# A change to a kernel

A Trainium2 kernel in raw Bass. Each change is traced through the code before it is run; then its result is given, and at the end why.

## The inputs

From the reference program:

~~~python
D_MODEL = 2048
BATCH = 1
SEQ = 256
DEPTH = 2
D_FOURIER = D_MODEL // 2
FOURIER_GROUPS = 8
FOURIER_GROUP_DIM = D_FOURIER // FOURIER_GROUPS
V_HEAD_DIM = 128
D_ATTN = D_MODEL // 2
N_HEADS = D_ATTN // V_HEAD_DIM
QK_NOPE_DIM = 128
QK_ROPE_DIM = 64
QK_HEAD_DIM = QK_NOPE_DIM + QK_ROPE_DIM
Q_LORA_RANK = D_MODEL // 4
KV_LORA_RANK = D_MODEL // 8
D_MIX = D_FOURIER + D_ATTN
IN_SPLITS = (D_FOURIER, D_FOURIER, Q_LORA_RANK, KV_LORA_RANK, QK_ROPE_DIM, D_ATTN)
D_IN = sum(IN_SPLITS)
ROPE_THETA = 10000.0
Q_BLOCK = 128
NORM_EPS = 1e-6
DEEPNORM_ALPHA = (2 * DEPTH) ** 0.25
DEEPNORM_BETA = (8 * DEPTH) ** -0.25
EPS = 1e-6
POOL_WINDOWS = (2, 4, 8, 16)
POOL_GROUPS = len(POOL_WINDOWS)
POOL_WIDTH = D_MODEL // 2
POOL_GC = POOL_WIDTH // POOL_GROUPS
DSA_HEADS = 16
DSA_HEAD_DIM = 64
DSA_WIDTH = DSA_HEADS * DSA_HEAD_DIM
IDX_HEADS = 16
IDX_DIM = 64
DSA_MAX_TOPK = 256
SWA_Q_HEADS = 32
SWA_KV_HEADS = 4
SWA_HEAD_DIM = 64
SWA_WIDTH = SWA_Q_HEADS * SWA_HEAD_DIM
def setup_inputs(seed=0):
    out = dict(first_inputs(seed))
    for name, value in second_inputs(seed + 1).items():
        if name != "x":
            out[name + "_2"] = value
    return out
def setup_inputs(seed=0):
    import zlib
    import numpy as np
    out = dict(_drawn_inputs(seed))
    spreads = {}
    factors = {'b_ada': 4.751,
     'q_norm': 8.0,
     'w_q_b': 3.031,
     'kv_norm': 8.0,
     'even_norm_2': 3.85,
     'even_pool_scale_2': 8.0,
     'even_q_gain_2': 8.0,
     'even_k_gain_2': 8.0,
     'odd_norm_2': 8.0,
     'odd_q_gain_2': 8.0,
     'odd_k_gain_2': 8.0,
     'odd_sinks_2': 34.63}
    for name, (base, spread) in spreads.items():
        noise = np.random.default_rng([zlib.crc32(name.encode()), seed]).standard_normal(out[name].shape)
        drawn = base * np.exp(spread * noise) if base else spread * noise
        out[name] = jnp.asarray(drawn.astype(out[name].dtype))
    for name, factor in factors.items():
        out[name] = (out[name] * factor).astype(out[name].dtype)
    return out
~~~

## The kernel

This version passes the check below. Parts that the changes do not touch are left out, as marked.

~~~python
import math
from collections import Counter
from contextlib import ExitStack
import numpy as np
import concourse.bass as bass
from concourse import mybir
F32 = mybir.dt.float32
F32R = mybir.dt.float32r
I32 = mybir.dt.int32
ALU = mybir.AluOpType
ACT = mybir.ActivationFunctionType
AX = mybir.AxisListType
D = 2048
S = 256
KT = D // 128
# ... lines 16 to 20 left out
SC = 1.0 / math.sqrt(192.0)
NSTG = 5
# ... lines 23 to 32 left out
PLACE = dict(qn=16, kvn=24, ps=28, en=36, on=52, even_q_gain_2=68, even_k_gain_2=69, odd_q_gain_2=70, odd_k_gain_2=71)
NV = 72
class Free:
    def __init__(self, bufs):
        self.free = [(b, ()) for b in bufs]
    def get(self):
        return self.free.pop(0)
    def put(self, b, *signals):
        self.free.append((b, signals))
class Plan:
    def __init__(self):
# ... lines 44 to 46 left out
        self.jobs = []
        self.banks = Free([0, 1])
# ... lines 49 to 52 left out
        self.stgs = Free(range(NSTG))
        self.accs = Free([0, 1])
# ... lines 55 to 60 left out
        self.h = [None] * KT
        self.z = [None] * KT
        self.y = [None] * KT
        self.half = {}
        self.x = {}
        self.mod = {}
# ... lines 67 to 72 left out
    def tick(self, name, by=1):
        self.count[name] += by
        return (name, self.count[name])
    def step(self, kind, **s):
        self.order.append((kind, s))
        return s
# ... lines 79 to 83 left out
    def start(self, gen):
        self.queued.append(gen)
    def round(self):
        while self.queued and len(self.active) < WINDOW:
            self.active.append(self.queued.pop(0))
# ... lines 89 to 96 left out
    def take(self, bufs):
        while not bufs.free:
            yield
        return bufs.get()
    def now(self, bufs):
        while not bufs.free:
            self.round()
        return bufs.get()
# ... lines 105 to 110 left out
    def prep(self, job):
        slot, free = self.stgs.get()
        job["slot"] = slot
        ld = self.tick(f"landed{slot}", 16 * len(job["src"]))
        job["ld"] = ld
        self.step("load", slot=slot, src=job["src"], free=free)
        if job["mode"] == "split":
            hi, hfree = self.his.get()
            lo, lfree = self.los.get()
            job["hi"], job["lo"] = hi, lo
            a, b = self.tick("hi"), self.tick("lo")
            self.step("split", slot=slot, n=job["n"], hi=hi, lo=lo, ld=ld, hfree=hfree, lfree=lfree, hi_done=a)
            self.stgs.put(slot, b)
            job["split"] = b
        elif job["mode"] == "ada":
            job["dve"](job)
    def run(self):
        n = len(self.jobs)
        for i in range(n + AHEAD):
            if i < n:
                self.prep(self.jobs[i])
            if i >= AHEAD:
                j = self.jobs[i - AHEAD]
                if j.get("pre"):
                    j["pre"]()
                if j.get("mm"):
# ... lines 137 to 143 stand in the diff
        g = {}
        n = sum(c[2] for c in cols)
        for q in range(8):
            src, at = [], 0
            for (w, c0, m) in cols:
                src.append((at, m, w, 2 * q, c0))
                at += m
            def body(job, q=q):
                if q == 0:
                    g["pair"], g["free"] = self.pairs.get()
                tok = self.tick("mm")
                self.step("mm", q=q, pair=g["pair"], free=g["free"] if q == 0 else (), split=job["split"],
                          hi=job["hi"], lo=job["lo"], units=units, h=[self.h[2 * q], self.h[2 * q + 1]])
                self.his.put(job["hi"], tok)
                self.los.put(job["lo"], tok)
                g["mm"] = tok
                self.mm_last = tok
            def done():
                free = post(g["pair"], g["mm"])
# ... lines 163 to 166 left out
            self.jobs.append(dict(mode="split", src=src, n=n, mm=body, pre=pre if q == 0 else late if q == 3 else None,
                                  post=done if q == 7 else None))
    def direct(self, nk, src, units, base, post, Tk, pre=None):
        g = {}
        nq = nk // 2
        for q in range(nq):
            def body(job, q=q):
                free = ()
                if q == 0:
                    g["pair"], free = self.pairs.get()
                tok = self.tick("mm")
                self.step("direct", q=q, nk=nk, pair=g["pair"], free=free, ld=job["ld"], lat=Tk["lat"], slot=job["slot"],
                          units=units, base=base)
                self.stgs.put(job["slot"], tok)
                g["mm"] = tok
            def done():
                free = post(g["pair"], g["mm"])
                self.pair_put(g["pair"], *free)
            self.jobs.append(dict(mode="raw", src=src(q), n=src(q)[0][1], mm=body, pre=pre if q == 0 else None,
                                  post=done if q == nq - 1 else None))
    def ada(self, l, c0, n):
        st, out = {}, []
        per = 1024 // n
        for q in range(KT // per):
            def body(job, q=q):
                free = ()
                if q == 0:
                    st["a"], free = self.accs.get()
                    st["t"] = [None, None]
                prev = list(st["t"])
                for i in range(per):
                    st["t"][i] = self.tick("ada")
                self.step("ada", slot=job["slot"], per=per, n=n, q=q, a=st["a"], free=free, prev=prev, ld=job["ld"])
                self.stgs.put(job["slot"], st["t"][per - 1])
            def fin():
                f = c0 // 128
                acc = st["t"][per - 1]
                mm = None
                if c0 < 2 * D:
                    b, fr = self.now(self.banks)
                    mm = self.tick("ada_mm")
                    u = self.tick("mod")
                    self.step("ada_col", bank=b, free=fr, n=n, per=per, a=st["a"], acc=acc, mm=mm, f=f, o=48 * l + f,
                              add=c0 >= D, mod_free=self.mod_free)
                    for g in range(n // 512):
                        self.mod[l, c0 // 512 + g] = u
                    self.banks.put(b, u)
                else:
                    for g in range(n // 512):
                        b, fr = self.now(self.banks)
                        mm, u = self.tick("ada_mm"), self.tick("gate_row")
                        gg = c0 // 512 + g - 8
                        self.step("ada_row", bank=b, free=fr, n=n, per=per, a=st["a"], acc=acc, mm=mm, g=g, gg=gg,
                                  r=48 * l + f + 4 * g, gate_free=self.gate_free[gg])
                        self.gate[gg] = u
                        self.banks.put(b, u)
# ... lines 223 to 228 stand in the diff
            b, fr = self.now(self.banks)
            mm = self.tick("tr_mm")
            i, ifree = self.now(self.tmps)
            a, hh, c = self.tick("tr_even" if q % 2 == 0 else "tr_odd"), self.tick("h_hi"), self.tick("h_lo")
            need = [t for k in (2 * q, 2 * q + 1) for t in (self.mod[l, 4 + k // 4], self.mod[l, k // 4])] if how == "mod" else []
            self.step("trans", q=q, how=how, bank=b, free=fr, src=toks, mm=mm, tmp=i, tfree=ifree, need=need, aff=a,
                      hh=hh, h_free=self.h_free)
            self.banks.put(b, a)
# ... lines 237 to 243 left out
    def mod_h(self, l, toks, qs=range(8)):
        self.transposed("mod", l, toks, qs)
        self.mod_free = self.h[KT - 1]
# ... lines 247 to 251 left out
    def post_norm(self, l):
        s = dict(l=l, ln=self.ln, x=self.x[1, 3], mv=self.small(4), v=self.small(2), y=self.small(2), t=self.small(2), tmp=[])
# ... lines 254 to 256 left out
        if l == 1:
            for t in range(2):
                for g in range(4):
                    i, ifree = self.now(self.tmps)
                    sq = self.tick("sumsq")
                    s["tmp"].append((i, ifree))
# ... lines 263 to 267 left out
    def gate_post(self, blocks):
        def post(pair, mm):
            if blocks[-1] == KT - 1:
# ... lines 271 to 273 left out
        def gate(pair, mm):
            free = []
            for j in range(2):
                b0 = blocks[2 * j]
                self.drain(lambda: self.z[b0] is not None and self.z[b0 + 1] is not None)
                i, ifree = self.now(self.tmps)
                th, pr, y = self.tick("gate_tanh"), self.tick("gate_in"), self.tick("gate_y")
                self.step("gate", b0=b0, tmp=i, tfree=ifree, pair=pair, j=j, mm=mm, th=th, pr=pr, z=[self.z[b0], self.z[b0 + 1]])
                free.append(pr)
# ... lines 283 to 285 left out
        return post
# ... lines 287 to 293 left out
    def y_rest(self):
# ... lines 295 to 298 left out
        for k in range(KT):
            self.z[k] = None
    def out_post(self, l, g):
        def post(pair, mm):
            free = []
            for t in range(2):
                a = self.tick("out_in")
                free.append(a)
                s = dict(l=l, g=g, t=t, pair=pair, mm=mm)
                if l < 2:
                    i, ifree = self.now(self.tmps)
                    x, st = self.tick("out_x"), self.tick("out_stat")
# ... lines 311 to 313 left out
                    self.x[t, g] = st
                elif l == 2:
                    i, ifree = self.now(self.tmps)
# ... lines 317 to 324 left out
        return post
# ... lines 326 to 334 left out
    def mla(self, l):
# ... lines 336 to 341 left out
        def raw_post(first, n):
            def post(pair, mm):
# ... lines 344 to 398 left out
        def u_post(j):
            def post(pair, mm):
# ... lines 401 to 442 left out
        def q_post(g):
            def post(pair, mm):
# ... lines 445 to 458 left out
        def kv_post(g):
            def post(pair, mm):
# ... lines 461 to 517 left out
        b, fr = yield from self.take(self.banks)
        mm = self.tick("sm_mm")
# ... lines 520 to 536 left out
        b, fr = yield from self.take(self.banks)
        mm = self.tick("smt_mm")
# ... lines 539 to 547 left out
        b, fr = yield from self.take(self.banks)
        mm = self.tick("sv_mm")
# ... lines 550 to 559 left out
        b, fr = yield from self.take(self.banks)
        mm = None
# ... lines 562 to 584 left out
    def k_norm(self, parts, sq, raw, gq, gk, Tk, second=False):
# ... lines 586 to 614 left out
    def even(self):
# ... lines 616 to 623 left out
        def iq_post(j):
            def post(pair, mm):
# ... lines 626 to 676 left out
        def q_post(j):
            def post(pair, mm):
# ... lines 679 to 681 left out
                self.step("iq_out", pair=pair, mm=mm, dst=Q2 + 4 * j * S, free=tuple(arf), sig="q2_out")
                return [a]
            return post
        for j in range(2):
            self.group([(w, 2048 + j * 512, 512)], A4, q_post(j))
        def p_post(j):
            def post(pair, mm):
                free = [x for f in self.accs.free for x in f[1]]
# ... lines 690 to 695 left out
            return post
# ... lines 697 to 716 left out
        for j in range(2):
            self.group([(w, j * 512, 512)], B2, p_post(j), pre=q_rinv if j == 0 else None)
# ... lines 719 to 723 left out
    def odd(self):
# ... lines 725 to 746 left out
        def q_post(j):
            def post(pair, mm):
# ... lines 749 to 751 left out
                self.step("iq_out", pair=pair, mm=mm, dst=IQ + 4 * j * S, free=tuple(arf), sig="q3_out")
# ... lines 753 to 755 left out
            return post
# ... lines 757 to 766 left out
    def interleave(self, n0, extra, n1, some):
        body = self.jobs[n0:]
        del self.jobs[n0:]
        out, e = [], 0
        for i, j in enumerate(body):
            due = some * (i + 1) / n1 if i < n1 else some + (len(extra) - some) * (i + 1 - n1) / (len(body) - n1)
            while e < len(extra) and e < due:
                out.append(extra[e])
                e += 1
            out.append(j)
        out += extra[e:]
        self.jobs.extend(out)
    def lead(self, pre, layer):
        n = len(self.jobs)
        begin = layer()
        def both():
            pre()
            begin()
        self.jobs[n]["pre"] = both
        return n
    def whole(self):
        self.banks.get()
        self.banks.put(0, ("ca", 1))
        begin0 = self.mla(0)
        first, rest = self.jobs[0:24], self.jobs[24:]
        del self.jobs[:]
# ... lines 793 to 799 stand in the diff
            if not held:
                self.jobs.extend(more)
            if q == 4:
                break
            def pre0(q=q):
                self.mod_h(0, tk0, (2 * q, 2 * q + 1))
                if q == 0:
                    begin0()
                if q == 3:
                    self.zw = self.h[KT - 1]
            first[2 * q]["pre"] = pre0
            held = [first[8 * g + 2 * q + i] for g in range(3) for i in range(2)]
        def setup_bias():
            b, fr = self.banks.get()
            self.step("bias", bank=b, free=fr)
            self.banks.put(b, self.tick("bias"))
        def setup():
            b1, f1 = self.banks.get()
            self.banks.put(b1, self.tick("vec"))
            b2, f2 = self.banks.get()
            self.banks.put(b2, self.tick("buckets"))
            b3, f3 = self.banks.get()
            self.banks.put(b3, self.tick("angle"))
# ... lines 823 to 829 stand in the diff
        ex = []
        for c0 in (2 * D, 2 * D + 1024):
            ex += self.ada(0, c0, 1024)
        for c0 in (0, 1024, D, D + 1024):
            ex += self.ada(1, c0, 1024)
        self.interleave(n0, ex, 52, 74)
        def pre1():
            tk, _, _ = self.post_norm(0)
            t2 = self.ln_to_h(tk[1])
            self.mod_h(1, t2)
            self.zw = self.h[KT - 1]
# ... lines 841 to 843 left out
        for c0 in (2 * D, 2 * D + 1024):
            ex += self.ada(1, c0, 1024)
        self.interleave(n1 + 4, ex, 72, 32)
        def pre2():
            tk, ss, st = self.post_norm(1)
            self.rms_to_h(st, ss, "en")
            self.zw = self.h[KT - 1]
        self.lead(pre2, self.even)
        self.w_out(2, "even_w_out")
        def pre3():
# ... lines 854 to 856 left out
            self.zw = self.h[KT - 1]
# ... lines 858 to 862 left out
def unit(kind, bk, off, c0, n=128, t=0):
    return dict(kind=kind, bk=bk, off=off, c0=c0, n=n, t=t)
# ... lines 865 to 868 left out
class Queue:
    def __init__(self, eng):
        self.eng, self.passed = eng, {}
    def wait_ge(self, signal):
        if signal is None:
            return
        name, v = signal
        if self.passed.get(name, 0) < v:
            self.passed[name] = v
            self.eng.wait_ge(SEM[name], v)
    def wait_all(self, signals):
        for s in signals:
            self.wait_ge(s)
SEM = {}
def build(nc, A):
    with ExitStack() as ctx:
        def sb(name, shape, dt=F32):
            return ctx.enter_context(nc.sbuf_tensor(name, shape, dt))
# ... lines 887 to 893 stand in the diff
            SEM[n] = ctx.enter_context(nc.semaphore(n))
        stg = [sb(f"stg{i}", [128, 2, 512]) for i in range(NSTG)]
        whi = [sb(f"whi{i}", [128, 2, 512], F32R) for i in range(NSPLIT)]
        wlo = [sb(f"wlo{i}", [128, 2, 512], F32R) for i in range(NSPLIT)]
        X = sb("X", [128, 2, D])
        Hh = sb("Hh", [128, KT, S], F32R)
        Hl = sb("Hl", [128, KT, S], F32R)
        Z = sb("Z", [128, KT, S])
        GT = sb("GT", [128, D])
        AC = sb("AC", [128, D])
# ... lines 904 to 909 stand in the diff
        SWP = sb("SWP", [128, 128])
        HLF = sb("HLF", [128, 192])
        TRI = sb("TRI", [128, 128])
        COS = sb("COS", [128, S])
        SIN = sb("SIN", [128, S])
        CSS = sb("CSS", [128, 2, 256])
        CF = sb("CF", [128, 2, 128])
        ROWS = sb("ROWS", [80, 128])
        VEC = sb("VEC", [128, 80])
        BRW = sb("BRW", [96, 128])
        BCL = sb("BCL", [128, 96])
        CA = sb("CA", [128, 16])
        MOD = sb("MOD", [128, 32])
        IB = sb("IB", [128, 3])
        INVF, BLK = IB[:, 0:1], IB[:, 1:3]
# ... lines 925 to 932 left out
        scr = nc.dram_tensor("r_scratch", [32, 384], F32, kind="Internal").ap()
# ... lines 934 to 949 left out
        def acc_of(s, i):
            return AC[:, s["a"] * 1024 + i * s["n"]:s["a"] * 1024 + (i + 1) * s["n"]]
        def staged(s, i):
            t = stg[s["slot"]]
            return t[:, i, :] if s["per"] == 2 else t[:, :, :].rearrange("p k n -> p (k n)")
        def pbuf(i):
            return RX[:, 0:512] if i == 2 else ar(PP + 512 * i, 512)
        def rbuf(i):
            return RX[:, 384 * (i - 2):384 * (i - 1)] if i > 1 else ar(RR + 384 * i, 384)
# ... lines 959 to 971 left out
        def upper(h):
            return slice(64 * (h % 2), 64 * (h % 2) + 64)
        const, vec, rope_tab = ("const_landed", 144), ("vec", 1), ("rope_tab", 2)
        c_in = ("c_landed", 32)
        def sync(e):
# ... lines 977 to 981 left out
            for kind, s in plan.order:
                if kind == "load":
                    slot = s["slot"]
                    q.wait_all(s["free"])
                    for (at, n, w, k, c0) in s["src"]:
                        if n <= 512:
                            dst = stg[slot][:, :, at:at + n]
                            src = weights[w][k * 128:(k + 2) * 128, c0:c0 + n].rearrange("(k p) n -> p k n", p=128)
                        else:
                            dst = stg[slot][:, :, :].rearrange("p k n -> p (k n)")
                            src = weights[w][k * 128:(k + 1) * 128, c0:c0 + n]
                        e.dma_start(dst, src).then_inc(SEM[f"landed{slot}"], 16)
            q.wait_ge(("out_landed", 128))
            q.wait_ge(("scr_landed", 16))
        def gpsimd(e):
            q = Queue(e)
            e.dma_start(BRW[:, :], A["b_ada"].rearrange("l (b p) -> (l b) p", p=128)).then_inc(SEM["brw_landed"], 16)
            for dst, src in (
# ... lines 1000 to 1002 left out
                    (AR[0:32, 0:384], cst[0:32, 4224:4608]), (ONE[:, :], cst[:, 4608:4736])):
                e.dma_start(dst, src).then_inc(SEM["const_landed"], 16)
            for place, n, src in (("qn", 8, A["q_norm"]), ("kvn", 4, A["kv_norm"]), ("ps", 8, A["even_pool_scale_2"]),
                                  ("en", 16, A["even_norm_2"]), ("on", 16, A["odd_norm_2"])):
                at = PLACE[place]
                e.dma_start(ROWS[at:at + n, :], src.rearrange("l (b p) -> (l b) p", p=128)).then_inc(SEM["rows_landed"], 16)
            for name in ("even_q_gain_2", "even_k_gain_2", "odd_q_gain_2", "odd_k_gain_2"):
                at = PLACE[name]
                for h in range(2):
                    src = cst[0:1, 4608:4672] if name.startswith("even") and h == 0 else A[name]
                    e.dma_start(ROWS[at:at + 1, 64 * h:64 * h + 64], src).then_inc(SEM["rows_landed"], 16)
# ... lines 1014 to 1016 left out
            def toeplitz(dst, h0, n):
                src = bass.AP(scr.tensor, h0 * 384, [[1, 128], [384, n], [1, 256]])
                e.dma_start(dst.rearrange("p (h j) -> p h j", h=n), src).then_inc(SEM["toep_landed"], 16)
            for kind, s in plan.order:
                if kind == "setup":
                    q.wait_ge(("buckets", 1))
                    e.dma_start(scr, AR[0:32, 896:1280]).then_inc(SEM["scr_landed"], 16)
# ... lines 1024 to 1027 left out
                elif kind == "ln_load":
                    q.wait_ge(s["scores"])
                    for o, v in ((0, A["ln_g"]), (D, A["ln_b"])):
                        src = bass.AP(v.tensor, s["l"] * D, [[0, 128], [1, D]])
                        e.dma_start(ar(o, D), src).then_inc(SEM["ln_landed"], 16)
                elif kind == "even_begin":
# ... lines 1034 to 1038 left out
                    q.wait_ge(("scr_landed", 16))
                    toeplitz(ar(T0, 4096), 0, 16)
                elif kind == "odd_begin":
# ... lines 1042 to 1047 left out
                    for h in range(32):
# ... lines 1049 to 1051 left out
                        e.tensor_tensor(t, t, ar(WM, 256), ALU.add).then_inc(SEM["toep_masked"], 1)
                elif kind == "out" and s["l"] == 3:
                    t, cs = s["t"], slice(s["g"] * 512, (s["g"] + 1) * 512)
                    q.wait_ge(s["done"])
                    e.dma_start(A["out"][0, t * 128:(t + 1) * 128, cs], X[:, t, cs]).then_inc(SEM["out_landed"], 16)
        def tensor(e):
            q = Queue(e)
            q.wait_ge(c_in)
            e.transpose(PB[0][:, 0:16], ROWS[0:16, :], IDN[0:16, 0:16]).then_inc(SEM["c_mm"], 1)
            def mm(out, l, r, start, stop):
                return e.matmul(out, l, r, start=start, stop=stop, skip_group_check=True)
            for kind, s in plan.order:
                if "bank" in s and kind != "setup":
                    B = PB[s["bank"]]
                if kind == "mm":
                    q.wait_all(s["free"])
                    q.wait_ge(s["split"])
                    H, L = whi[s["hi"]], wlo[s["lo"]]
                    ins = None
                    for kk in range(2):
# ... lines 1072 to 1074 left out
                        for u in s["units"]:
                            b = PM[2 * s["pair"] + u["bk"]]
                            first = k == 0 and u["bk"] not in opened
                            opened.add(u["bk"])
                            wh, wl = (W[:, kk, u["c0"]:u["c0"] + u["n"]] for W in (H, L))
                            if u["kind"] == "A":
# ... lines 1081 to 1083 left out
                                ins = mm(out, wl, Hh[:, k, :], False, k == KT - 1)
                            else:
                                out = b[:, u["off"]:u["off"] + u["n"]]
                                tk = slice(u["t"] * 128, u["t"] * 128 + 128)
                                mm(out, Hh[:, k, tk], wh, first, False)
                                mm(out, Hh[:, k, tk], wl, False, False)
                                ins = mm(out, Hl[:, k, tk], wh, False, k == KT - 1)
                    ins.then_inc(SEM["mm"], 1)
                elif kind == "direct":
                    q.wait_all(s["free"])
                    q.wait_ge(s["ld"])
                    q.wait_ge(s["lat"])
                    W = stg[s["slot"]]
                    ins = None
                    for kk in range(2):
                        k = 2 * s["q"] + kk
                        opened = set()
                        for u in s["units"]:
                            b = PM[2 * s["pair"] + u["bk"]]
                            first = k == 0 and u["bk"] not in opened
                            opened.add(u["bk"])
                            x = ar(LAT + (s["base"] + k) * S, S)
                            a = W[:, kk, u["c0"]:u["c0"] + 128]
                            if u["kind"] == "A":
                                ins = mm(b[:, u["off"]:u["off"] + S], a, x, first, k == s["nk"] - 1)
                            else:
                                a = bass.AP(a.tensor, a.offset, [list(a.ap[0]), [256, 2], [1, 128]])
# ... lines 1111 to 1116 stand in the diff
                    q.wait_ge(const)
                    nb, per = s["n"] // 128, s["per"]
                    for j in range(nb):
                        for m in range(per):
                            ins = mm(B[:, j:j + 1], acc_of(s, m)[:, j * 128:(j + 1) * 128], ONE[:, 0:1],
                                     j == 0 and m == 0, m == per - 1)
                    ins.then_inc(SEM["ada_mm"], 1)
                elif kind == "ada_row":
                    q.wait_all(s["free"])
                    q.wait_ge(s["acc"])
                    q.wait_ge(const)
                    g = s["g"]
                    for m in range(s["per"]):
                        mm(B[:, :], ONE[:, :], acc_of(s, m)[:, g * 512:(g + 1) * 512], m == 0, False)
# ... lines 1131 to 1134 left out
                    ins.then_inc(SEM["ada_mm"], 1)
                elif kind == "bias":
# ... lines 1137 to 1140 left out
                elif kind == "setup":
# ... lines 1142 to 1144 left out
                    e.transpose(b1[:, 0:NV], ROWS[0:NV, :], IDN[0:NV, 0:NV]).then_inc(SEM["set_mm"], 1)
                    q.wait_all(s["free"][1])
                    q.wait_ge(("rel_landed", 32))
                    q.wait_ge(const)
                    e.matmul(b2[0:32, 0:384], AR[0:32, 384:416], AR[0:32, 0:384], start=True, stop=True).then_inc(SEM["set_mm"], 1)
                    q.wait_all(s["free"][2])
                    q.wait_ge(("rope_arg", 1))
                    e.matmul(b3[:, 0:S], ONE[0:1, :], AR[0:1, 1280:1536], start=True, stop=True).then_inc(SEM["set_mm"], 1)
                elif kind == "trans":
                    q.wait_all(s["free"])
                    q.wait_ge(c_in)
                    for kk in range(2):
                        for t in range(2):
                            k = 2 * s["q"] + kk
                            q.wait_ge(s["src"][t])
# ... lines 1160 to 1162 left out
                elif kind == "rope_mm":
                    q.wait_ge(s["x"])
                    q.wait_ge(const)
                    q.wait_all(s["free"])
                    e.matmul(B[:, 0:S], ROT[:, :], ar(s["dst"], S), start=True, stop=True).then_inc(SEM["rope_mm"], 1)
                elif kind == "lat_sum":
                    q.wait_all(s["free"])
                    q.wait_ge(const)
                    n = 0
                    for (first, nb, col) in ((0, 4, 0), (4, 2, 2)):
                        for t in range(2):
                            for k in range(nb):
                                q.wait_ge(s["sq"][first + k])
                                ins = mm(B[:, col + t:col + t + 1], ar(SQ + (first + k) * S + t * 128, 128), ONE[:, 0:1],
# ... lines 1177 to 1179 left out
                elif kind == "lat_bc":
                    q.wait_ge(s["d"])
                    e.matmul(B[:, :], ONE[:, :], TMP[s["tmp"]][:, :], start=True, stop=True).then_inc(SEM["lat_bc"], 1)
                elif kind == "fs_mm":
                    q.wait_ge(s["u"])
                    q.wait_all(s["free"])
                    q.wait_ge(const)
# ... lines 1187 to 1189 left out
                elif kind == "fc_mm":
                    q.wait_ge(s["fs"])
                    q.wait_all(s["free"])
                    T = pbuf(s["buf"])
                    for t, o in enumerate((slice(0, 129), slice(129, 256))):
# ... lines 1195 to 1266 left out
                elif kind == "qsum":
                    q.wait_ge(s["a"])
                    q.wait_ge(const)
                    q.wait_all(s["free"])
                    k, nb = s["k"], s["nb"]
                    for t in range(2):
                        o = t * 2 * nb + 2 * k
                        ins = mm(B[:, o:o + 2], ar(SQ2 + s["buf"] * 512 + t * 128, 128), BLK, k == 0 and t == 0, k == nb - 1 and t == 1)
# ... lines 1275 to 1302 left out
                elif kind == "kn_sum":
                    q.wait_ge(s["sq"])
                    q.wait_ge(const)
                    q.wait_all(s["free"])
                    for t in range(2):
                        ins = mm(B[:, 2 * t:2 * t + 2], ar(SQ2 + s["so"] + t * 128, 128), BLK, t == 0, True)
# ... lines 1309 to 1318 left out
        def scalar(e):
            q = Queue(e)
            q.wait_ge(("c_mm", 1))
            e.activation(CA[:, :], PB[0][:, 0:16], ACT.Tanh, scale=0.5).then_inc(SEM["c_tanh"], 1)
            def act(out, x, f=ACT.Copy, **k):
                return e.activation(out, x, f, **k)
            for kind, s in plan.order:
                if "bank" in s and kind != "setup":
                    B = PB[s["bank"]]
                if "pair" in s:
                    P0, P1 = PM[2 * s["pair"]], PM[2 * s["pair"] + 1]
                if kind == "split":
                    q.wait_ge(s["ld"])
# ... lines 1332 to 1337 stand in the diff
                    gg = s["gg"]
                    act(GT[:, gg * 512:(gg + 1) * 512], B[:, :]).then_inc(SEM["gate_row"], 1)
                elif kind == "setup":
                    for n, T in enumerate((SIN, COS)):
                        q.wait_ge(("rope_arg", 2 + n))
                        act(T[:, :], T[:, :], ACT.Sin).then_inc(SEM["rope_tab"], 1)
                elif kind == "trans":
                    if s["q"] % 2:
# ... lines 1346 to 1348 left out
                        for kk in range(2):
                            k = 2 * s["q"] + kk
                            out, pin = TMP[s["tmp"]][:, kk * S:(kk + 1) * S], B[:, kk * S:(kk + 1) * S]
                            if s["how"] == "mod":
                                ins = act(out, pin, ACT.Identity, bias=MOD[:, k:k + 1], scale=MOD[:, 16 + k:17 + k])
# ... lines 1354 to 1361 left out
                elif kind == "ln":
# ... lines 1363 to 1365 left out
                    act(XN[:, 1, :], X[:, 1, :], ACT.Identity, bias=sm(s["nb"], 1), scale=sm(y, 1)).then_inc(SEM["xn1"], 1)
# ... lines 1367 to 1382 left out
                elif kind == "y_split":
                    sl = slice(2 * s["q"], 2 * s["q"] + 2)
# ... lines 1385 to 1393 left out
                elif kind == "raw_out":
                    q.wait_ge(s["raw"])
# ... lines 1396 to 1431 left out
                elif kind == "exp":
                    q.wait_ge(s["nmx"])
                    q.wait_all(s["bfree"])
                    for t in range(2):
                        ins = act(pbuf(s["buf"])[:, t * S:(t + 1) * S], B[:, t * S:(t + 1) * S], ACT.Exp,
                                  bias=sm(s["nm"] + t, 1), scale=SC, accum_out=sm(s["ss"] + t, 1))
# ... lines 1438 to 1446 left out
                elif kind == "sm_exp":
                    q.wait_ge(s["nmx"])
                    L = rbuf(s["buf"])
                    for (o, n, t) in ((0, 128, 0), (128, 256, 1)):
                        ins = act(L[:, o:o + n], L[:, o:o + n], ACT.Exp, bias=sm(s["nm"] + t, 1), accum_out=sm(s["ss"] + t, 1))
                    if s["layer"] == "odd":
                        h = s["h"]
                        ins = act(sm(s["es"], 2), sm(s["nm"], 2), ACT.Exp, bias=SNK[:, h:h + 1])
# ... lines 1455 to 1463 left out
                elif kind == "qsq":
                    q.wait_ge(s["q"])
                    q.wait_all(s["bfree"])
                    act(ar(SQ2 + s["buf"] * 512, S), ar(s["src"], S), ACT.Square).then_inc(SEM["qsq"], 1)
                elif kind == "iq_out":
                    q.wait_ge(s["mm"])
                    q.wait_all(s["free"])
                    for m in range(2):
                        act(ar(s["dst"] + 2 * m * S, 512), (P0, P1)[m][:, :]).then_inc(SEM[s["sig"]], 1)
# ... lines 1473 to 1482 left out
                elif kind == "p_out":
                    q.wait_ge(s["mm"])
                    q.wait_all(s["free"])
                    dst = AC[:, s["j"] * 1024:(s["j"] + 1) * 1024].rearrange("p (g t n) -> p g t n", g=2, t=2)
                    for t in range(2):
                        ins = act(dst[:, :, t, :], (P0, P1)[t][:, :].rearrange("p (g n) -> p g n", g=2))
# ... lines 1489 to 1506 left out
        def vector(e):
            q = Queue(e)
            own = [0]
            def seen(ins):
                own[0] += 1
                ins.then_inc(SEM["ve"], 1)
                return ("ve", own[0])
            def stt(out, in0, scalar, in1, op0, op1):
                return e.scalar_tensor_tensor(out=out, in0=in0, scalar=scalar, in1=in1, op0=op0, op1=op1)
            def rsqrt(v, y, t, ready, last="ve"):
                q.wait_ge(ready)
                a = seen(e.tensor_scalar(y.bitcast(I32), v.bitcast(I32), -0.5, 1597463007.0, ALU.mult, ALU.add))
                for i in range(3):
                    q.wait_ge(a)
                    a = seen(e.tensor_tensor(t, y, y, ALU.mult))
                    q.wait_ge(a)
                    a = seen(stt(t, t, -0.5, v, ALU.mult, ALU.mult))
                    q.wait_ge(a)
                    ins = stt(y, t, 1.5, y, ALU.add, ALU.mult)
                    if i == 2 and last != "ve":
                        ins.then_inc(SEM[last], 1)
# ... lines 1528 to 1537 stand in the diff
                e.tensor_copy(VEC[:, 0:NV], b1[:, 0:NV]).then_inc(SEM["vec"], 1)
                q.wait_ge(("pos_landed", 16))
                e.tensor_copy(AR[0:1, 1280:1536], AR[0:1, 512:768].bitcast(I32)).then_inc(SEM["rope_arg"], 1)
                q.wait_ge(("set_mm", 2))
                e.tensor_copy(AR[0:32, 896:1280], b2[0:32, 0:384]).then_inc(SEM["buckets"], 1)
                q.wait_ge(("set_mm", 3))
                q.wait_ge(const)
                e.tensor_scalar(ar(1536, S), b3[:, 0:S], INVF, None, ALU.mult).then_inc(SEM["angle"], 1)
                MAGIC = 12582912.0
                C1, C2 = 6.28125, 0.0019340515136718750
                C3 = 2 * math.pi - C1 - C2
                for n, (dst, shift) in enumerate(((SIN, 0.0), (COS, 0.25))):
                    q.wait_ge(("angle", 1))
                    a = seen(e.tensor_scalar(ar(2048, S), ar(1536, S), 1 / (2 * math.pi), shift, ALU.mult, ALU.add))
                    q.wait_ge(a)
                    a = seen(e.tensor_scalar(ar(2048, S), ar(2048, S), MAGIC, MAGIC, ALU.add, ALU.subtract))
                    q.wait_ge(a)
                    a = seen(stt(ar(2304, S), ar(2048, S), -C1, ar(1536, S), ALU.mult, ALU.add))
                    for c in (C2, C3):
                        q.wait_ge(a)
                        a = seen(stt(ar(2304, S), ar(2048, S), -c, ar(2304, S), ALU.mult, ALU.add))
                    q.wait_ge(a)
                    a = seen(e.tensor_scalar(dst[:, :], ar(2304, S), 2 * math.pi * shift, 3.1415925, ALU.add, ALU.min))
                    q.wait_ge(a)
                    e.tensor_scalar(dst[:, :], dst[:, :], -3.1415925, None, ALU.max).then_inc(SEM["rope_arg"], 1)
            def meanvar(s, last, ready):
                mv, v = sm(s["mv"], 4), sm(s["v"], 2)
                q.wait_ge(ready)
                for t in range(2):
                    a = seen(e.bn_aggr(mv[:, 2 * t:2 * t + 2], STA[:, t, :, :]))
                q.wait_ge(a)
                a = seen(e.tensor_scalar(v, mv[:, 1::2], EPS, None, ALU.add))
                return rsqrt(v, sm(s["y"], 2), sm(s["t"], 2), a, last)
            for kind, s in plan.order:
                if "bank" in s and kind != "setup":
# ... lines 1573 to 1575 left out
                if kind == "split":
                    n = s["n"]
                    q.wait_ge(s["hi_done"])
                    q.wait_ge(s["ld"])
                    q.wait_all(s["lfree"])
                    e.tensor_tensor(wlo[s["lo"]][:, :, 0:n], stg[s["slot"]][:, :, 0:n], whi[s["hi"]][:, :, 0:n].bitcast(F32),
                                    ALU.subtract).then_inc(SEM["lo"], 1)
                elif kind == "ada":
                    q.wait_ge(s["ld"])
                    q.wait_ge(("ca", 1))
                    q.wait_all(s["free"])
                    for i in range(s["per"]):
                        k = s["per"] * s["q"] + i
                        if s["q"] == 0:
                            ins = e.tensor_scalar(acc_of(s, i), staged(s, i), CA[:, k:k + 1], None, ALU.mult)
                        else:
# ... lines 1592 to 1597 stand in the diff
                    q.wait_ge(s["mm"])
                    q.wait_ge(("bias", 1))
                    q.wait_ge(s["mod_free"])
                    ins = e.tensor_tensor(dst, B[:, 0:nb], BCL[:, o:o + nb], ALU.add)
                    if s["add"]:
                        q.wait_ge(seen(ins))
                        ins = e.tensor_scalar(dst, dst, 1.0, None, ALU.add)
                    ins.then_inc(SEM["mod"], 1)
                elif kind == "bias":
                    q.wait_ge(("bias_mm", 1))
                    e.tensor_copy(BCL[:, :], B[:, 0:96]).then_inc(SEM["bias"], 1)
                elif kind == "setup":
                    setup(s)
                elif kind == "trans":
                    T = TMP[s["tmp"]]
                    if s["q"] % 2 == 0:
# ... lines 1614 to 1616 left out
                        for kk in range(2):
                            k = 2 * s["q"] + kk
                            out, pin = T[:, kk * S:(kk + 1) * S], B[:, kk * S:(kk + 1) * S]
                            if s["how"] == "mod":
                                ins = e.tensor_scalar(out, pin, MOD[:, 16 + k:17 + k], MOD[:, k:k + 1], ALU.mult, ALU.add)
# ... lines 1622 to 1626 left out
                    sl = slice(2 * s["q"], 2 * s["q"] + 2)
# ... lines 1628 to 1631 left out
                elif kind == "ln":
                    q.wait_ge(s["x"])
                    for t in range(2):
                        for g in range(4):
                            a = seen(e.bn_stats(STA[:, t, g, :], X[:, t, g * 512:(g + 1) * 512]))
# ... lines 1637 to 1642 left out
                elif kind == "rms":
# ... lines 1644 to 1646 left out
                    a = seen(e.tensor_reduce(v, two(ss), AX.X, ALU.add))
                    q.wait_ge(a)
                    a = seen(e.tensor_scalar(v, v, 1.0 / D, EPS, ALU.mult, ALU.add))
# ... lines 1650 to 1653 left out
                elif kind == "post_norm":
# ... lines 1655 to 1657 left out
                    for t in range(2):
                        q.wait_ge(a)
                        b = seen(stt(X[:, t, :], X[:, t, :], mv[:, 2 * t:2 * t + 1], ar(0, D), ALU.subtract, ALU.mult))
                        q.wait_ge(b)
                        stt(X[:, t, :], X[:, t, :], y[:, t:t + 1], ar(D, D), ALU.mult, ALU.add).then_inc(SEM["post_norm"], 1)
                elif kind == "gate":
# ... lines 1664 to 1666 left out
                    stt(T[:, :], T[:, :], 1.0, pb[:, :], ALU.add, ALU.mult).then_inc(SEM["gate_in"], 1)
# ... lines 1668 to 1670 left out
                elif kind == "y_split":
                    sl = slice(2 * s["q"], 2 * s["q"] + 2)
# ... lines 1673 to 1676 left out
                elif kind == "out":
# ... lines 1678 to 1680 left out
                    if s["l"] < 2:
                        T = TMP[s["tmp"]]
# ... lines 1683 to 1687 left out
                        stt(x, x, ALPHA, T[:, :], ALU.mult, ALU.add).then_inc(SEM["out_x"], 1)
                        q.wait_ge(s["sum"])
                        e.bn_stats(STA[:, t, g, :], x).then_inc(SEM["out_stat"], 1)
                    else:
                        e.tensor_tensor(x, pb[:, :], x, ALU.add).then_inc(SEM["out_in"], 1)
                elif kind == "raw_out":
# ... lines 1694 to 1696 left out
                    e.tensor_copy(ar(RAW + s["o"], S), (P0, P1)[b // 2][:, (b % 2) * S:(b % 2 + 1) * S]).then_inc(SEM["raw"], 1)
                elif kind == "rope":
                    T, dst = TMP[s["tmp"]], ar(s["dst"], S)
                    q.wait_ge(s["mm"])
                    q.wait_ge(rope_tab)
                    q.wait_all(s["tfree"])
                    e.tensor_tensor(T[:, 0:S], B[:, 0:S], SIN[:, :], ALU.mult).then_inc(SEM["rope_sin"], 1)
                    a = seen(e.tensor_tensor(dst, dst, COS[:, :], ALU.mult))
                    q.wait_ge(s["sin"])
                    q.wait_ge(a)
                    e.tensor_tensor(dst, dst, T[:, 0:S], ALU.add).then_inc(SEM["rope"], 1)
                elif kind == "lat_y":
                    v = sm(s["v"], 4)
                    q.wait_ge(s["mm"])
                    seen(e.tensor_scalar(v[:, 0:2], B[:, 0:2], 1.0 / 512, EPS, ALU.mult, ALU.add))
                    a = seen(e.tensor_scalar(v[:, 2:4], B[:, 2:4], 1.0 / 256, EPS, ALU.mult, ALU.add))
                    rsqrt(v, sm(s["y"], 4), sm(s["t"], 4), a, "lat_y")
                elif kind == "lat_diag":
                    y = sm(s["y"], 4)
                    q.wait_ge(s["ry"])
                    q.wait_ge(const)
# ... lines 1718 to 1721 left out
                elif kind == "lat":
                    q.wait_ge(s["mm"])
                    q.wait_ge(vec)
                    for k in range(6):
                        g = PLACE["qn"] + 4 * s["l"] + k if k < 4 else PLACE["kvn"] + 2 * s["l"] + k - 4
                        o = 0 if k < 4 else S
                        q.wait_ge(s["raw"][k])
                        ins = stt(ar(LAT + k * S, S), ar(RAW + k * S, S), VEC[:, g:g + 1], B[:, o:o + S], ALU.mult, ALU.mult)
                    ins.then_inc(SEM["lat"], 1)
                elif kind == "fw":
# ... lines 1732 to 1735 left out
                    e.tensor_tensor(Z[:, g, 1:128], Z[:, g, 1:128], B[:, 129:256], ALU.add).then_inc(SEM["fw_z"], 1)
# ... lines 1737 to 1799 left out
                elif kind == "rinv_in":
                    n, v = s["n"], s["v"]
                    q.wait_ge(s["mm"])
                    e.tensor_scalar(RIW[:, v:v + n], B[:, 0:n], 1.0 / 64, EPS, ALU.mult, ALU.add).then_inc(SEM["rinv_in"], 1)
# ... lines 1804 to 1810 left out
                elif kind == "kn_diag":
# ... lines 1812 to 1819 left out
                    q.wait_ge(const)
# ... lines 1821 to 1824 left out
                elif kind == "kn":
                    k, g1, g2 = ar(s["ko"], S), s["g1"], s["g2"]
                    q.wait_ge(s["mm"])
                    q.wait_ge(s["raw"])
# ... lines 1829 to 1855 left out
                elif kind == "top_tri":
                    q.wait_ge(s["last"])
                    q.wait_ge(const)
# ... lines 1859 to 1868 left out
                elif kind == "mask":
# ... lines 1870 to 1873 left out
                    e.tensor_tensor(ar(MSK + 256, 128), ar(MSK + 256, 128), TRI[:, :], ALU.add).then_inc(SEM["mask"], 1)
# ... lines 1875 to 1964 left out
~~~

## The check

Each version is built for the chip and then run in the instruction-level simulator with its race detector on. The run must end, and the outputs must be finite and agree with the reference within bounds. A version can fail by a data race, a semaphore race, a deadlock, NaN or inf, wrong values, a read of memory that it has not written, or a refusal by the build. The simulator fills memory that was never written with NaN and refuses most reads of bytes that still belong to an earlier tile.

## Change 1, to the kernel above

~~~diff
--- before.py
+++ after.py
@@ -137,7 +137,7 @@
                     j["mm"](j)
                 if j.get("post"):
                     j["post"]()
-                if j["mode"] != "ada":
+                if j["mode"] in ("split", "raw"):
                     self.round()
                     self.round()
     def group(self, cols, units, post, pre=None, late=None):
@@ -223,6 +223,37 @@
                 self.accs.put(st["a"], mm)
             src = (0, n, f"w_ada{l}", per * q, c0)
             out.append(dict(mode="ada", src=[src], n=n, dve=body, post=fin if q == KT // per - 1 else None))
+        return out
+    def ada_pe(self, g):
+        st, out = {}, []
+        for q in range(KT // 2):
+            for half in range(2):
+                def body(job, q=q, half=half):
+                    if half == 0:
+                        st["shift"] = job
+                        if q == 0:
+                            st["bank"], st["free"] = self.now(self.banks)
+                        return
+                    other = st["shift"]
+                    mm = self.tick("adap_mm")
+                    self.step("adap", q=q, bank=st["bank"], free=st["free"] if q == 0 else (),
+                              slots=[other["slot"], job["slot"]], ld=[other["ld"], job["ld"]])
+                    self.stgs.put(other["slot"], mm)
+                    self.stgs.put(job["slot"], mm)
+                    st["mm"] = mm
+                def fin():
+                    a, afree = self.accs.get()
+                    ev = self.tick("adap_out")
+                    self.step("adap_out", bank=st["bank"], mm=st["mm"], a=a, free=afree)
+                    self.banks.put(st["bank"], ev)
+                    b, fr = self.now(self.banks)
+                    mm, u = self.tick("ada_mm"), self.tick("mod")
+                    self.step("adap_col", bank=b, free=fr, a=a, ev=ev, mm=mm, f=4 * g)
+                    self.banks.put(b, u)
+                    self.accs.put(a, mm)
+                    self.mod[0, g] = self.mod[0, 4 + g] = u
+                src = (0, 512, "w_ada0", 2 * q, half * D + g * 512)
+                out.append(dict(mode="pe", src=[src], n=512, mm=body, post=fin if q == KT // 2 - 1 and half else None))
         return out
     def transposed(self, how, l, toks, qs=range(8)):
         for q in qs:
@@ -793,7 +824,7 @@
         tk0 = self.ln_to_h(("x_landed", 32))
         held = []
         for q in range(5):
-            more = self.ada(0, q * 512, 512) + self.ada(0, D + q * 512, 512) if q < 4 else []
+            more = self.ada_pe(q) if q < 4 else []
             for i, j in enumerate(held):
                 self.jobs.append(j)
                 self.jobs.extend(more[i * 16 // 6:(i + 1) * 16 // 6])
@@ -823,7 +854,7 @@
             self.step("setup", bank=[b1, b2, b3], free=[f1, f2, f3])
             self.ar = (("scr_landed", 16), ("rope_tab", 2))
         self.jobs[6]["pre"] = setup_bias
-        self.jobs[12]["pre"] = setup
+        self.jobs[14]["pre"] = setup
         n0 = len(self.jobs)
         self.jobs.extend(rest)
         self.w_out(0, "w_out0")
@@ -887,7 +918,7 @@
         plan = Plan().whole()
         names = sorted(plan.count)
         names += ["x_landed", "c_landed", "const_landed", "brw_landed", "rows_landed", "pos_landed", "rel_landed",
-                  "scr_landed", "out_landed", "c_mm", "c_tanh", "c_act", "ca", "set_mm", "rope_arg", "rope_tab",
+                  "scr_landed", "out_landed", "c_mm", "c_tanh", "c_act", "ca", "cz", "set_mm", "rope_arg", "rope_tab",
                   "bias_mm", "ve", "ae"]
         SEM.clear()
         for n in names:
@@ -904,6 +935,7 @@
         TMP = [sb(f"TMP{i}", [128, 512]) for i in range(2)]
         AR = sb("AR", [128, 14080])
         RX = sb("RX", [128, 768])
+        CZ = RX[:, 0:512].rearrange("p (k n) -> p k n", k=16)
         IDN = sb("IDN", [128, 128])
         ONE = sb("ONE", [128, 128])
         ROT = sb("ROT", [128, 128])
@@ -1111,6 +1143,25 @@
                                 ins = mm(b[:, u["off"]:u["off"] + 256], x[:, u["t"] * 128:u["t"] * 128 + 128], a,
                                          first, k == s["nk"] - 1)
                     ins.then_inc(SEM["mm"], 1)
+                elif kind == "adap":
+                    q.wait_all(s["free"])
+                    q.wait_ge(("cz", 1))
+                    for half in range(2):
+                        q.wait_ge(s["ld"][half])
+                    for i in range(2):
+                        k = 2 * s["q"] + i
+                        for half in range(2):
+                            o = 64 * half + 32 * i
+                            ins = mm(B[o:o + 32, :], CZ[:, k, :], stg[s["slots"][half]][:, i, :], s["q"] == 0, s["q"] == KT // 2 - 1)
+                    ins.then_inc(SEM["adap_mm"], 1)
+                elif kind == "adap_col":
+                    q.wait_all(s["free"])
+                    q.wait_ge(s["ev"])
+                    q.wait_ge(const)
+                    x = acc_of(dict(a=s["a"], n=512), 0)
+                    for j in range(4):
+                        ins = mm(B[:, 2 * j:2 * j + 2], x[:, j * 128:(j + 1) * 128], BLK, j == 0, True)
+                    ins.then_inc(SEM["ada_mm"], 1)
                 elif kind == "ada_col":
                     q.wait_all(s["free"])
                     q.wait_ge(s["acc"])
@@ -1332,6 +1383,10 @@
                     q.wait_all(s["hfree"])
                     n = s["n"]
                     act(whi[s["hi"]][:, :, 0:n], stg[s["slot"]][:, :, 0:n]).then_inc(SEM["hi"], 1)
+                elif kind == "adap_out":
+                    q.wait_ge(s["mm"])
+                    q.wait_all(s["free"])
+                    act(acc_of(dict(a=s["a"], n=512), 0), B[:, :]).then_inc(SEM["adap_out"], 1)
                 elif kind == "ada_row":
                     q.wait_ge(s["mm"])
                     q.wait_ge(s["gate_free"])
@@ -1528,10 +1583,14 @@
                         return None
                     a = seen(ins)
                 return a
+            z = seen(e.memset(CZ[:, :, :], 0.0))
             q.wait_ge(("c_tanh", 1))
             a = seen(stt(CA[:, :], CA[:, :], 1.0, PB[0][:, 0:16], ALU.add, ALU.mult))
             q.wait_ge(a)
             e.tensor_scalar(CA[:, :], CA[:, :], 0.5, None, ALU.mult).then_inc(SEM["ca"], 1)
+            q.wait_ge(z)
+            q.wait_ge(("ca", 1))
+            e.tensor_copy(CZ[:, :, 0], CA[:, :]).then_inc(SEM["cz"], 1)
             def setup(s):
                 b1, b2, b3 = (PB[b] for b in s["bank"])
                 q.wait_ge(("set_mm", 1))
@@ -1592,6 +1651,15 @@
                             q.wait_ge(s["prev"][i])
                             ins = stt(acc_of(s, i), staged(s, i), CA[:, k:k + 1], acc_of(s, i), ALU.mult, ALU.add)
                         ins.then_inc(SEM["ada"], 1)
+                elif kind == "adap_col":
+                    f = s["f"]
+                    q.wait_ge(s["mm"])
+                    q.wait_ge(("bias", 1))
+                    e.tensor_tensor(MOD[:, f:f + 4], B[:, 0:8:2], BCL[:, f:f + 4], ALU.add)
+                    dst = MOD[:, 16 + f:20 + f]
+                    a = seen(e.tensor_tensor(dst, B[:, 1:8:2], BCL[:, 16 + f:20 + f], ALU.add))
+                    q.wait_ge(a)
+                    e.tensor_scalar(dst, dst, 1.0, None, ALU.add).then_inc(SEM["mod"], 1)
                 elif kind == "ada_col":
                     nb, f, o = s["n"] // 128, s["f"], s["o"]
                     dst = MOD[:, f:f + nb]
~~~

### Trace

1. The diff, hunk by hunk.
 - `run`: rounds only after modes "split" and "raw".
 - `ada_pe(g)`: 8 × 2 jobs of mode "pe"; takes stgs, one bank held over the group, one acc; ticks `adap_mm`, `adap_out`, `ada_mm`, `mod`.
 - `whole`: `ada_pe(q)` replaces two `ada` calls; `setup` moves from job 12 to job 14.
 - Names: semaphore `cz`. Buffer view: `CZ`, RX[:, 0:512] seen as 16 × 32.
 - PE: `adap` (four 32-partition outputs in one bank) and `adap_col` (8 columns).
 - ACT: `adap_out`, bank to AC.
 - DVE: prelude memset and copy into CZ; `adap_col` into MOD.

2. Job counts. `range(KT // 2)` is 8 with two halves, so 16 jobs, matching `more[i * 16 // 6:...]`: slices 0:2, 2:5, 5:8, 8:10, 10:13, 13:16. Group 0 is jobs 0 to 15, so job 6 is (q=3, half 0) and job 14 is (q=7, half 0). `prep` has no branch for "pe", so it only emits the load, and `mm=body` then runs AHEAD jobs later.

3. Does `stgs.get()` ever pop an empty list? A pair returns its slots only in the half 1 body. At `prep(i)`, jobs i-AHEAD to i hold slots, plus one dangling half 0 when i-AHEAD is a half 1: AHEAD+2 in all, against NSTG = 5. AHEAD is left out, so it needs a bound. `his` is popped in `prep` and returned at the matmul, so a run of split jobs needs NSPLIT ≥ AHEAD+1.

4. Bounding NSPLIT by space, in bytes per partition: stg 20480; X, Hh, Hl, Z 65536; GT and AC 16384; TMP 4096; AR 56320; RX 3072; IDN, ONE, ROT, SWP 2048; HLF 768; TRI 512; COS and SIN 2048; CSS 2048; CF 1024; ROWS, VEC, BRW, BCL, CA, MOD, IB 1932. That is 176268 without the unprinted tensors. Each split pair adds 8192: four give 209036, five give 217228. The Trainium skill's SBUF page leaves about 208 KiB, 212992, usable. Five do not fit there, so NSPLIT ≤ 4 and AHEAD ≤ 3. The peak is then 5 slots, exactly the pool. Split jobs between a half 0 and its half 1 return their slot inside `prep`, so a mixed window stays within five too. This closes, without slack. The change adds no tensor, as CZ is a view.

5. Banks. `whole` leaves the list as [1, 0(ca)]. Job 0 takes bank 1. Job 6: `setup_bias` takes and returns bank 0. Job 14: three gets all give bank 0, with f1 = bias, f2 = vec, f3 = buckets. Can that stall? PE does the transpose, waits `vec` (DVE after set_mm 1), does the matmul, waits `buckets` (DVE after set_mm 2), and then needs `rope_arg` 1, issued by DVE before `buckets`. No cycle. Job 15's `fin` returns bank 1 and then takes bank 0 with `angle`. In later groups, `pre0` runs at held[0], before the group's first job, and `transposed` returns each bank at once. No printed point needs two banks while one is held.

6. Load and indices. For g=1, q=3, half 1: rows 768 to 1023, columns 2560 to 3071, into `stg[:, 0:2, 0:512]`. `adap` uses `CZ[:, k, :]` with k = 2q+i, so 6 and 7 pair with `stg[..., i, :]`. Last trip q=7: k = 14 and 15. The ld values rise by 16 per load, and a slot is reloaded only after its `adap_mm`, which the PE issues after waiting both lds.

7. PSUM bits. Outputs are at o = 64·half + 32·i: 0, 64, 32, 96. At q=0 all four have start True in one bank; does one clear another's bits? The Trainium skill's PSUM page says `first_mm` clears the bank on the quadrants written only, and each output is one whole quadrant. At q=1 to 7 each quadrant accumulates its own sum. A 32-column output starting at 96 is a legal column tile by the tensor engine page (0/32/64/96), and both operands start at partition 0. Column tiles of one bank may be written together. One increment on the last matmul suffices, as matmuls complete in order.

8. CZ content. `z = seen(e.memset(CZ...))`, then `wait_ge(z)`, `wait_ge(("ca", 1))`, `tensor_copy(CZ[:, :, 0], CA)`: 16 elements at step 32, shapes agree, RAW and WAW waited. PE waits `cz`. Thus row o of each quadrant holds the partial sum and the other 31 rows are zero, all written, so `adap_out` reads no unwritten PSUM.

9. Who else writes RX? `pbuf(2)` and `rbuf(2)`, `rbuf(3)`. Layer 0's group posts come at q=7 of the held jobs, which follow the last `ada_pe(3)` job in `self.jobs`. Those buffers take score and Fourier results derived from later PE matmuls, so the `mm` semaphore is raised after every `adap` on the same in-order PE. Some writers are left out, but no printed line fills RX ahead of those posts.

10. `adap_out` waits `adap_mm` and the acc's free tokens, writes AC[:, a·1024 : +512] and signals. `adap_col` on PE waits `ev`, `const` and its bank. BLK columns feed sums over 64-row heads (`1.0 / 64` in `rinv_in`), so column 0 adds partitions 0-63 (shift, even and odd k) and column 1 adds 64-127 (scale). j=0 starts the bank; j=1 to 3 find clear bits at columns 2 to 7 and overwrite. Correct. The acc is put back with `ada_mm`; later `ada` steps wait it through `free`.

11. DVE `adap_col`. MOD[:, f:f+4] from columns 0,2,4,6 plus BCL f; MOD[:, 16+f:20+f] from 1,3,5,7 plus BCL 16+f, then +1 after `wait_ge(a)`. This matches the old `o=48 * l + f` and `add`. The first add has no increment; does `mod` cover it? The third instruction carries it, and the Trainium skill gives DVE a strict FIFO, so it finishes after the first. The dropped `mod_free` wait: each group writes new columns (f = 0, 4, 8, 12) that no earlier `trans` reads, as `mod_h(0, tk0, (2q, 2q+1))` reads k = 4q to 4q+3 only after `mod[0, q]` and `mod[0, 4+q]`. Closed.

12. Order and semaphores. Every wait names a token ticked by an earlier plan step, by its own step or in the prelude, and no cycle shows within a step, so the in-order queues form no cycle. `adap_mm` and `ada_mm` come from PE alone, `adap_out` from ACT, `mod` and `cz` from DVE, each in plan order. `sorted(plan.count)` creates the new names `adap_mm` and `adap_out`; `cz` is in the list added to `names`. Dropping `round` for "pe" delays no generator: every layer 0 post follows the adap jobs, and split jobs still round.

13. Weighing. No fault was found. The tightest point is the staging pool, exactly full by step 4. The riskiest new access is the four-quadrant accumulation in one bank, closed by the quadrant-wide zero region and `s["q"] == 0`; the RX alias is next, closed by job order. Residual doubt lies in hidden lines and the builder's view of partition 96. The forecast is a pass.

Verdict before the run: it passes the check (chance of passing: 83 in 100).

### Result

The version passed the check. It also gave the right result on a Trainium2 chip.

## Why change 1 passed

A near version failed with a data race:

~~~text
PsumBankConflict: PSUM bank conflict (core 0): PE WRITE(PB0) and the earlier PE WRITE(PB0) both use PSUM bank 4, partitions 0-31, and nothing orders them: the earlier instruction is PE instruction #41 and engine PE is only synchronized with PE instructions through #37. PSUM collision: two Tensor Engine matmuls from different row tiles (stationary operands at SBUF partitions 0 and 64, tiling mode 64x128) write the same PSUM bank quadrant (partitions 0-127 and 0-127) without ordering. The PE array runs different row tiles of one tiling mode concurrently; on trn2 this is NRT error 1004 (PSUM_COLLISION) at 4 or more fp32 columns per matmul and silently wrong sums at 1-2 columns.
[cut]
~~~

From that version to this one:

~~~diff
--- before.py
+++ after.py
@@ -1160,9 +1160,6 @@
                     q.wait_ge(const)
                     x = acc_of(dict(a=s["a"], n=512), 0)
-                    for half in range(2):
-                        r = slice(64 * half, 64 * half + 64)
-                        for j in range(4):
-                            o = 4 * half + j
-                            ins = mm(B[:, o:o + 1], x[r, j * 128:(j + 1) * 128], ONE[r, 0:1], o == 0, True)
+                    for j in range(4):
+                        ins = mm(B[:, 2 * j:2 * j + 2], x[:, j * 128:(j + 1) * 128], BLK, j == 0, True)
                     ins.then_inc(SEM["ada_mm"], 1)
                 elif kind == "ada_col":
@@ -1659,7 +1656,7 @@
                     q.wait_ge(s["mm"])
                     q.wait_ge(("bias", 1))
-                    e.tensor_tensor(MOD[:, f:f + 4], B[:, 0:4], BCL[:, f:f + 4], ALU.add)
+                    e.tensor_tensor(MOD[:, f:f + 4], B[:, 0:8:2], BCL[:, f:f + 4], ALU.add)
                     dst = MOD[:, 16 + f:20 + f]
-                    a = seen(e.tensor_tensor(dst, B[:, 4:8], BCL[:, 16 + f:20 + f], ALU.add))
+                    a = seen(e.tensor_tensor(dst, B[:, 1:8:2], BCL[:, 16 + f:20 + f], ALU.add))
                     q.wait_ge(a)
                     e.tensor_scalar(dst, dst, 1.0, None, ALU.add).then_inc(SEM["mod"], 1)
~~~

The place most easily broken is the fold of the four quadrant sums in `adap_col`. After `adap_out`, rows 0 and 32 of the accumulator carry the shift sums and rows 64 and 96 the scale sums, so the fold must treat partitions 0-63 and 64-127 apart.

The passing version does it with `x[:, j * 128:(j + 1) * 128]` against `BLK`: both operands span all 128 partitions, so each matmul uses every row of the array, and the two columns of `BLK` do the separating. No two of the four matmuls lie in different row tiles.

The near version sliced the operands with `r = slice(64 * half, 64 * half + 64)`. Its stationary operands started at SBUF partitions 0 and 64, two row tiles, and both wrote all 128 partitions of one bank. The message names exactly this: "tiling mode 64x128", PB0, bank 4.

The deciding rule stands in the message and on the skill's PSUM page: different row tiles may not write one bank at the same time, and software must order them. The `adap` matmuls are safe because `CZ` and `stg` start at partition 0: they differ only in column tile, and write disjoint quadrants. The DVE reads `B[:, 0:8:2]` and `B[:, 1:8:2]` follow the interleaved columns.

The trace in hindsight. The forecast was right. Step 7 closes the `adap` writes by column tiles and operands starting at partition 0; step 10 checks the `BLK` fold's sums and bits but never says that its full-height operands avoid row tiles, the near version's fault.

The job order in steps 9 and 12 holds. The jobs interleaved with `ada_pe(3)` are the `held` list made in the pass q=2, which are jobs 4 and 5 of each group. The q=7 jobs enter `held` at the end of the pass q=3 and are appended in the pass q=4, where `more` is empty, so their posts follow every job of `ada_pe(3)`.

Step 9 on RX rests on left-out writers; step 3's AHEAD and step 4's space sum on unprinted values. The pass settles slots, space and RX for the simulator.

To carry over. When a change splits a matmul's operands by partition, check the start partition of the stationary operand: matmuls from different row tiles of one tiling mode must not write the same PSUM bank quadrant unordered, while column tiles writing separate quadrants may.
